# A change to a kernel

A Trainium2 kernel in raw Bass. Each change is traced through the code before it is run; then its result is given, and at the end why.

## The inputs

From the reference program:

~~~python
D_MODEL = 1024
BATCH = 1
SEQ = 1024
DEPTH = 1
DEC_BATCH = 8
DEC_SEQ = 4
PAST_LEN = 4096
PAGE_SIZE = 128
HEAD_DIM = 64
ATT_HEADS = 8
ATT_KV_HEADS = 2
ATT_REP = ATT_HEADS // ATT_KV_HEADS
CMP_BLOCK = 32
CMP_STRIDE = 16
CMP_HIDDEN = 64
SEL_BLOCK = 64
SEL_TOPN = 16
WINDOW = 512
SEL_Q_BLOCK = 64
WIN_Q_BLOCK = 128
N_BUCKETS = 32
MAX_DISTANCE = 128
SSD_HEADS = 8
SSD_HEAD_DIM = 64
SSD_GROUPS = 2
SSD_REP = SSD_HEADS // SSD_GROUPS
SSD_STATE = 64
SSD_CONV = 4
SSD_CHUNK = 128
D_ATT = ATT_HEADS * HEAD_DIM
D_SSD = SSD_HEADS * SSD_HEAD_DIM
D_MIX = D_ATT + D_SSD
D_KV = ATT_KV_HEADS * HEAD_DIM
D_CONV = D_SSD + 2 * SSD_GROUPS * SSD_STATE
D_FF = ((8 * D_MODEL // 3 + 255) // 256) * 256
OFF_KV = D_ATT
OFF_GATE = OFF_KV + 6 * D_KV
OFF_Z = OFF_GATE + 3 * ATT_HEADS
OFF_XBC = OFF_Z + D_SSD
OFF_DT = OFF_XBC + D_CONV
D_IN = OFF_DT + SSD_HEADS
RMS_EPS = 1e-6
SEL_FORCE = 1e30
kernel_name = 'hymba_nsa_ssd_step'
~~~

The reference program's inputs, by name, type and shape:

~~~text
x_prompt: float32 [1, 1024, 1024]
x_sample: float32 [8, 4, 1024]
cache_k_cmp: float32 [1, 320, 128, 2, 64]
cache_v_cmp: float32 [1, 320, 128, 2, 64]
cache_k_sel: float32 [1, 320, 128, 2, 64]
cache_v_sel: float32 [1, 320, 128, 2, 64]
cache_k_win: float32 [1, 8, 512, 2, 64]
cache_v_win: float32 [1, 8, 512, 2, 64]
state_conv: float32 [1, 8, 3, 768]
state_ssm: float32 [1, 8, 8, 64, 64]
page_table: int32 [8, 32]
norm_mix: float32 [1, 1024]
w_in: float32 [1, 1024, 2592]
q_norm: float32 [1, 64]
k_norm: float32 [1, 64]
cmp_pe: float32 [1, 2, 32, 64]
cmp_w1: float32 [1, 2, 32, 64, 64]
cmp_w2: float32 [1, 2, 64, 64]
rel_bias: float32 [32, 8]
conv_w: float32 [1, 4, 768]
conv_b: float32 [1, 768]
dt_bias: float32 [1, 8]
a_log: float32 [1, 8]
d_skip: float32 [1, 8]
ssd_norm: float32 [1, 512]
w_out: float32 [1, 1024, 1024]
norm_ffn: float32 [1, 1024]
w_gate: float32 [1, 1024, 2816]
w_up: float32 [1, 1024, 2816]
w_down: float32 [1, 2816, 1024]
~~~

## The kernel

This version passes the check below. Parts that the changes do not touch are left out, as marked.

~~~python
import math
from collections import deque, namedtuple
from contextlib import ExitStack, contextmanager
import numpy as np
import concourse.bass as bass
from concourse import mybir
from concourse.alu_op_type import AluOpType as ALU
ACT = mybir.ActivationFunctionType
AX = mybir.AxisListType
F32 = mybir.dt.float32
U32 = mybir.dt.uint32
I32 = mybir.dt.int32
P = 128
DM, SEQ, DB, DS, PAST, PAGE = 1024, 1024, 8, 4, 4096, 128
HD, NH, NG, REP = 64, 8, 2, 4
CSTRIDE, CHID, SELB, TOPN, WIN = 16, 64, 64, 15, 512
# ... lines 17 to 35 left out
HI, LO = 0, 1
# ... lines 37 to 60 left out
    at, out = 0, []
# ... lines 62 to 85 left out
def named(**values):
    return namedtuple("Named", list(values))(**values)
# ... lines 88 to 113 left out
        self.engine, self.sem, self.n = engine, sem, 0
# ... lines 115 to 125 left out
PIECE = TOK // 3
# ... lines 127 to 142 left out
        at = (g * REP + 2 * rp) * BCOPIES * BIASW + 127 - p0
        sp.dma_start(m.table[p0:p0 + BCOPIES, k % 2, :, SEQ - 256:SEQ],
                     bass.AP(m.negbias_dram.tensor, at, [[BIASW - 1, BCOPIES], [BCOPIES * BIASW, 2], [1, 256]])).then_inc(sem, 16)
def stage_project(nc, io, m):
# ... lines 147 to 164 left out
    CMP_BLOCKS = (6, 7)
    step = lambda kv, after: last_item[CMP_BLOCKS[kv]] + after
# ... lines 167 to 179 left out
    early = Region(nc, m.att_end, m.end)
# ... lines 181 to 237 left out
    FIRST_WIN = (SEQ - WIN) // P
# ... lines 239 to 242 left out
    with stage(nc, "x_loaded*3 raw_landed*3 first_landed*3 w_first w_hi w_ready x_root x_scaled x_turned u_whole u_hi u_ready projected taken_a "
# ... lines 244 to 279 left out
        with nc.Block() as block:
            @block.sync
            def _(sp):
# ... lines 283 to 296 left out
                def store_back(b, i):
                    which = blocks[b][1]
                    lo, hi = back_groups[i]
# ... lines 300 to 310 left out
                    if which in (4, 5):
                        lo0, lo, hi = lo, max(lo, FIRST_WIN), hi
# ... lines 313 to 386 left out
            def _(pe):
# ... lines 388 to 420 left out
                def turn_back(b, i):
# ... lines 422 to 428 left out
                    lo, hi = back_groups[i]
# ... lines 430 to 527 left out
            def _(act):
# ... lines 529 to 540 left out
                def w_hi(b, half):
# ... lines 542 to 549 left out
                def take_conv(i):
# ... lines 551 to 555 left out
                    bank, lo = m.bank[i % 4], 3 + p * PIECE
# ... lines 557 to 609 left out
                def copy_back(b, i):
                    k = n_back[b, i]
                    lo, hi = back_groups[i]
# ... lines 613 to 697 left out
            def _(pool):
                def w_lo(b):
# ... lines 700 to 726 left out
            def _(dve):
# ... lines 728 to 743 left out
                def u_lo(j):
                    r = slice(j * P, j * P + rows[j])
                    for h in range(2):
                        dve.wait_ge(s.u_hi, 2 * j + h + 1)
                        nc.vector.tensor_tensor(u[:, LO, 4 * h:4 * h + 4, r], ut_of(j)[:, 4 * h:4 * h + 4, 0:rows[j]],
                                                u[:, HI, 4 * h:4 * h + 4, r].bitcast(F32), ALU.subtract).then_inc(s.u_ready, 1)
                def w_lo_first(half):
                    dve.wait_ge(s.w_hi, half + 1)
                    nc.vector.tensor_tensor(wp[:, 0, LO, 4 * half:4 * half + 4, :], raw_of(half),
                                            wp[:, 0, HI, 4 * half:4 * half + 4, :].bitcast(F32),
                                            ALU.subtract).then_inc(s.w_first, 1)
# ... lines 755 to 768 left out
                def take(i):
# ... lines 770 to 781 left out
                    lo = 3 + p * PIECE
                    r = 64 if kind[b] == SMALL else P
                    nc.vector.tensor_copy(ev[0:r, slot_of[b], lo:lo + PIECE], m.bank[i % 4][0:r, 0:PIECE]).then_inc(s.taken_v, 1)
# ... lines 785 to 827 left out
                def keys_lo(b):
# ... lines 829 to 832 left out
                    nc.vector.scalar_tensor_tensor(m.kd[64:P, br, 1, :], src[64:P, :], -1.0, m.kd[64:P, br, 1, :].bitcast(F32),
                                                   ALU.mult, ALU.subtract).then_inc(s.keys_split, 1)
                def low_steps():
                    dve.wait_ge(s.copied_back, n_back[kind.index(SMALL), 2] + 1)
# ... lines 837 to 855 left out
                def normed(i):
# ... lines 857 to 877 left out
                    lo = 3 + p * PIECE
# ... lines 879 to 959 left out
def stage_ssd(nc, io, m):
# ... lines 961 to 1004 left out
    with stage(nc, "cmp_loaded padded zeroed db_ready sums_ready sums_taken ex_ready s0_turned s0_taken cm_ready cpad_ready diag_ready bm_ready "
# ... lines 1006 to 1008 left out
        with nc.Block() as block:
# ... lines 1010 to 1122 left out
            def _(act):
# ... lines 1124 to 1139 left out
                def take_out(b):
                    act.wait_ge(s.turned_out, b + 1)
                    nc.scalar.activation(hout[:, b, :, :, :].rearrange("p i g n -> p (i g n)"), m.bank[TURN][:, 0:256],
                                         ACT.Copy).then_inc(s.out_taken, 1)
# ... lines 1144 to 1196 left out
            def _(dve):
                chain = Chain(dve, s.dve_c)
                def prologue():
# ... lines 1200 to 1215 left out
                    nc.vector.tensor_tensor(sums_s[:, DIFF, :], sums_s[:, TOT, :], sums_s[:, AC, :],
                                            ALU.subtract).then_inc(s.sums_taken, 1)
# ... lines 1218 to 1314 left out
def stage_prompt_attention(nc, io, m):
# ... lines 1316 to 1373 left out
    with stage(nc, "gates_out gates_in tables q_loaded*2 q_split zeroed table_in*2 scored prepared exp_done rated scaled turned copied_v copied_a weighted o_taken dve_c pool_c") as s:
        def copied(engine, F):
            engine.wait_ge(s.copied_a if by_act[F] else s.copied_v, copies_before[F])
        with nc.Block() as block:
# ... lines 1378 to 1411 left out
            def _(pe):
                def scores(u, i):
# ... lines 1414 to 1419 left out
                    lo = (t + 1) * P - keys
# ... lines 1421 to 1466 left out
            def copy(engine, v, f):
                F = first_fill[v] + f
                engine.wait_ge(s.turned, F + 1)
                if F >= SLOTS_P:
                    engine.wait_ge(s.weighted, F - SLOTS_P + 1)
# ... lines 1472 to 1480 left out
            def region(n, keys):
# ... lines 1482 to 1506 left out
            def _(pool):
                chain = Chain(pool, s.pool_c)
                def split_queries(u):
# ... lines 1510 to 1517 left out
                    nc.gpsimd.tensor_tensor(part[:, LO, :, :], raw, part[:, HI, :, :].bitcast(F32),
                                            ALU.subtract).then_inc(s.q_split, 1)
# ... lines 1520 to 1628 left out
        _, u, sh, h = chunk
# ... lines 1630 to 1636 left out
def sample_attention(nc, io, m, w):
    c = m.c
    order, chunks = sample_order(), sample_chunks()
    at = {fill: f for f, fill in enumerate(order)}
# ... lines 1641 to 1657 left out
    with stage(nc, "zeroed q_placed turned copied_v copied_a used grouped w2_in win_k_in win_v_in shifted added hidden_done projected "
# ... lines 1659 to 1661 left out
        def copied(engine, f):
            engine.wait_ge(s.copied_a if ACT_FILLS[f] else s.copied_v, copies_before[f])
        def used(engine, *fill):
            engine.wait_ge(s.used, at[fill] + 1)
        def chunk_here(engine, chunk):
            n = chunk_at[chunk]
            engine.wait_ge(m.ring_landed[n % RING], 16 * (n // RING + 1))
        def ring(chunk):
            return ring_slot(m, chunk_at[chunk])
        with nc.Block() as block:
# ... lines 1672 to 1722 left out
            def _(pe):
                def turn(f):
# ... lines 1725 to 1729 left out
                    if kind == "comp":
                        u, q = hb, i
                        G = 2 * u + q // 4
                        pe.wait_ge(s.grouped, 2 * G + 2)
                        pieces = [(w.xr[:, G % 2, h, g * 512 + (q % 4) * P:g * 512 + (q % 4 + 1) * P], P)
                                  for g in range(NG) for h in range(2)]
                    elif kind == "keys":
# ... lines 1737 to 1739 left out
                        pieces = [(ring(chunk)[:, ((4 * sg + k) % 8) * P:((4 * sg + k) % 8 + 1) * P], P) for k in range(4)]
                    elif kind == "kc":
                        pe.wait_ge(s.k_normed, hb + 1)
                        pieces = [(w.kraw[:, hb, (4 * i + j) * P:(4 * i + j + 1) * P], P) for j in range(4)]
                    elif kind == "win":
                        pe.wait_ge(s.win_k_in, 16 * (hb + 1))
                        pieces = [(w.wk[:, i, j * P:(j + 1) * P], P) for j in range(4)]
                    elif i < 8:
                        pe.wait_ge(s.s_exp, 4 * hb + i // 2 + 1)
                        pieces = [(w.ss[:, DS + (4 * i + k) * P:DS + (4 * i + k + 1) * P], P) for k in range(4)]
                    elif i == 8:
                        pe.wait_ge(s.c_weights, hb + 1)
                        pe.wait_ge(s.w_exp, hb + 1)
                        pieces = [(w.pc[:, 0:P], P), (w.pc[:, P:2 * P], P), (w.sw[:, 0:P], P), (w.sw[:, P:2 * P], P)]
                    else:
                        pieces = [(w.sw[:, 2 * P:3 * P], P), (w.sw[:, 3 * P:4 * P], P), (w.sw[:, WIN:WIN + DS], DS),
# ... lines 1756 to 1759 left out
                def compress(f, u, q):
# ... lines 1761 to 1770 left out
                    mm.then_inc(s.used, 1)
# ... lines 1772 to 1782 left out
                def score_compressed(f, hb):
# ... lines 1784 to 1791 left out
                    mm.then_inc(s.used, 2)
# ... lines 1793 to 1802 left out
                def score(f, hb, j):
# ... lines 1804 to 1814 left out
                    mm.then_inc(s.used, 4)
                def score_window(f, hb):
# ... lines 1817 to 1822 left out
                    mm.then_inc(s.used, 4)
# ... lines 1824 to 1831 left out
                def weigh(f, hb, i):
# ... lines 1833 to 1850 left out
                    mm.then_inc(s.used, 1)
# ... lines 1852 to 1870 left out
            def copy(engine, f):
                kind, hb, i = order[f][:3]
                engine.wait_ge(s.turned, f + 1)
                if f >= SLOTS:
                    engine.wait_ge(s.used, f - SLOTS + 1)
# ... lines 1876 to 1886 left out
            def weights_turned(engine, i):
                engine.wait_ge(s.turned, at["weights", 0, i] + 1)
            @block.scalar
            def _(act):
                chain = Chain(act, s.act_c)
                def shift(u):
# ... lines 1893 to 1895 left out
                    nc.scalar.activation(w.up[0:CHID, :], m.bank[u % 2][CHID:P, 0:256], ACT.Copy).then_inc(s.shifted, 1)
                    nc.scalar.activation(w.up[CHID:P, :], m.bank[u % 2][0:CHID, 256:512], ACT.Copy).then_inc(s.shifted, 1)
# ... lines 1898 to 1925 left out
                def raw_scores(hb, j):
# ... lines 1927 to 1931 left out
                    nc.scalar.activation(w.ss[:, DS + j * 512:DS + (j + 1) * 512], m.bank[(j + 1) % 2][:, :],
                                         ACT.Copy).then_inc(s.raw_taken, 1)
# ... lines 1934 to 1968 left out
            def _(dve):
# ... lines 1970 to 2040 left out
                def block_mask():
                    chain(nc.vector.match_replace(w.left[:, :], w.top[:, 8:16], w.left[:, :], -1.0))
                    nc.vector.tensor_scalar(w.mask[:, :], w.left[:, 0:64], 0.0, NEG, ALU.is_ge, ALU.mult).then_inc(s.masked, 1)
# ... lines 2044 to 2165 left out
    w.left = sb("not_selected", [P, SCORES])
    w.top = sb("top", [P, 16])
# ... lines 2168 to 2176 left out
def stage_finish_mixer(nc, io, m):
# ... lines 2178 to 2195 left out
    with stage(nc, "o_loaded x_loaded*3 w_hi w_split w_split_pool turned mT_hi mT_ready mixed h_ready h_stored h_normed "
                   "h_turned u_whole u_sum u_hi u_split h_root h_rstd act_c h_early") as s:
        with nc.Block() as block:
# ... lines 2199 to 2227 left out
            def _(act):
                chain = Chain(act, s.act_c)
                def mix_hi(j, halves=range(2)):
                    for h in halves:
# ... lines 2232 to 2235 left out
                        nc.scalar.activation(mT[:, j % 2, HI, 4 * h:4 * h + 4, 0:rows[j]], mixed_T(j, h),
                                             ACT.Copy).then_inc(s.mT_hi, 1)
# ... lines 2238 to 2243 left out
                for k in range(KT):
# ... lines 2245 to 2248 left out
                    nc.scalar.activation(wo[:, HI, k, :], raw[:, k, :], ACT.Copy, scale=gain).then_inc(s.w_hi, 1)
                for j in range(n + 1):
                    if j + 1 < n:
                        mix_hi(j + 1)
                    if j >= 1:
                        i = j - 1
                        statistics(i)
                        for p in {5: range(7)}.get(i, ()):
                            act.wait_ge(s.u_sum, 5)
                            x_hi = m.u[0, PRODUCTS[p], HI]
                            nc.scalar.activation(x_hi[:, :, :], m.u_whole[0, PRODUCTS[p]][:, :, :], ACT.Copy).then_inc(s.u_hi, 1)
# ... lines 2260 to 2307 left out
            def _(pool):
                for k in SPLIT_BY_POOL:
                    pool.wait_ge(s.w_hi, k + 1)
                    nc.gpsimd.tensor_tensor(wo[:, LO, k, :], raw[:, k, :], wo[:, HI, k, :].bitcast(F32),
                                            ALU.subtract).then_inc(s.w_split_pool, 1)
            @block.vector
            def _(dve):
                def mix_lo(j, halves=range(2)):
                    for h in halves:
                        dve.wait_ge(s.mT_hi, 2 * j + h + 1)
                        nc.vector.tensor_tensor(mT[:, j % 2, LO, 4 * h:4 * h + 4, 0:rows[j]], mixed_T(j, h),
                                                mT[:, j % 2, HI, 4 * h:4 * h + 4, 0:rows[j]].bitcast(F32),
                                                ALU.subtract).then_inc(s.mT_ready, 1)
                for k in range(KT):
# ... lines 2322 to 2325 left out
                    dve.wait_ge(s.w_hi, k + 1)
                    if k < 4:
                        x_ = nc.vector.tensor_tensor(wo[:, LO, k, :], raw[:, k, :], wo[:, HI, k, :].bitcast(F32), ALU.subtract)
                    else:
                        x_ = nc.vector.scalar_tensor_tensor(wo[:, LO, k, :], raw[:, k, :], m.ssdg[:, k - 4:k - 3],
                                                            wo[:, HI, k, :].bitcast(F32), ALU.mult, ALU.subtract)
                    x_.then_inc(s.w_split, 1)
                for j in range(n + 1):
                    if j + 1 < n:
                        mix_lo(j + 1)
                    if j >= 1:
# ... lines 2337 to 2362 left out
                        for k in {4: range(5)}.get(i, ()):
# ... lines 2364 to 2368 left out
                        for p in {5: range(3), 6: range(3, 7)}.get(i, ()):
                            dve.wait_ge(s.u_hi, p + 1)
                            lo = m.u[0, PRODUCTS[p], LO]
                            nc.vector.tensor_tensor(lo[:, :, :], m.u_whole[0, PRODUCTS[p]][:, :, :], m.u[0, PRODUCTS[p], HI][:, :, :].bitcast(F32),
                                                    ALU.subtract).then_inc(s.u_split, 1)
FT = DFF // P
QUARTER = TOK // 4
PRODUCTS = (1, 3, 5, 4, 2, 6, 7)
U_WHOLE = {(0, 0): 2, (0, 1): 6, (1, 0): 7, (1, 1): 5}
U_SUMS = ((1, 2, 5, ALU.add), (3, 6, 5, ALU.subtract), (4, 7, 2, ALU.subtract), (6, 2, 6, ALU.add), (7, 7, 5, ALU.add))
W_SUMS = {1: ((0, 0), (1, 1), ALU.add), 5: ((0, 0), (0, 1), ALU.add), 2: ((1, 0), (1, 1), ALU.add),
          6: ((1, 0), (0, 0), ALU.subtract), 7: ((0, 1), (1, 1), ALU.subtract)}
SUM_AT = {i: k + 1 for k, (i, _, _, _) in enumerate(U_SUMS)}
W_PLAIN = {3: (0, 0), 4: (1, 1)}
# ... lines 2383 to 2399 stand in the diff
def g_block(i, p):
    return (i - 1) * PAIRS + p
def place_token_sums(nc, m, u0, u1_low, u1, u1_last):
    kh = KT // 2
    size = kh * QUARTER * 4
# ... lines 2405 to 2414 left out
    rest = [(i, part) for i in range(1, 8) for part in (HI, LO) if not (part == LO and i in (2, 5, 6, 7))]
    for k, (i, part) in enumerate(rest):
# ... lines 2417 to 2420 left out
def stage_ffn(nc, io, m):
# ... lines 2422 to 2425 left out
    top = Region(nc, m.gate_raw_end, m.end)
    up_raw = top("w_up_raw", [P, KT, 2 * P])
    raw = [m.gate_raw, up_raw]
    wp, w_whole = {}, {}
    for n in range(14):
        region = mid if n < 11 else top
        w_whole[n // 7, n % 7] = nc.alloc_sbuf_tensor_at(f"w_whole_{n}", [P, kh, P], F32, offset=region.at + kh * P * 4)
        wp[n // 7, n % 7] = region(f"w_sum_{n}", [P, 2, kh, P], F32R)
# ... lines 2434 to 2439 left out
    pairs = PAIRS
    last = pairs - 1
    odd_sum = top("s_6", [P, NC])
    cross_sum = nc.alloc_sbuf_tensor_at("s_1", [P, NC], F32, offset=c_low)
# ... lines 2444 to 2447 left out
    def piece(side, f_k):
# ... lines 2449 to 2455 left out
        return v if reg is None else reg * mul + v
    def over_pairs(engine, turn):
        turn((None, 0), True)
        with engine.Fori(0, pairs - 2) as t:
            turn((t, 1), True)
# ... lines 2461 to 2467 stand in the diff
            def _(sp):
                def load(t, side):
                    sp.dma_start(raw[side][:, :, :], sides[side][:, :, t, :].rearrange("p c o q -> p (c o) q")
                                 ).then_inc(s.landed[side], 16)
                def block_of(t, i):
                    b = g_block(i, t[1])
                    return slice(b, b + 1) if t[0] is None else bass.ds(t[0] + b, 1)
                def to_block(t, i, src):
                    return sp.dma_start(m.g_dram[:, block_of(t, i), :], src.unsqueeze(1))
                def store_rest(t, tg):
                    f = slice(2 * t[1], 2 * t[1] + 2) if t[0] is None else bass.ds(t[0] * 2 + 2 * t[1], 2)
                    return sp.dma_start(m.rest_dram[:, f, tg * NS // 2:(tg + 1) * NS // 2], e[:, tg, :, NC:2 * QUARTER])
                def store_first(t):
                    sp.wait_ge(s.g_ready, at(t, 8, 8))
                    to_block(t, 3, e[:, 0, 0, 0:NC]).then_inc(s.plain_stored, 16)
                    store_rest(t, 0).then_inc(s.plain_stored, 16)
                def store_second(t):
                    sp.wait_ge(s.g_ready, at(t, 8, 12))
                    to_block(t, 4, e[:, 1, 1, 0:NC]).then_inc(s.second_stored, 16)
                    store_rest(t, 1).then_inc(s.second_stored, 16)
                    sp.wait_ge(s.t_sum, at(t, 5, 3))
                    to_block(t, 5, e[:, 0, 0, 0:NC]).then_inc(s.s5_stored, 16)
# ... lines 2490 to 2492 left out
                    to_block(t, 7, e[:, 0, 1, 0:NC]).then_inc(s.first_stored, 16)
                    sp.wait_ge(s.t_sum, at(t, 5, 5))
                    to_block(t, 2, e[:, 1, 0, 0:NC]).then_inc(s.second_stored, 16)
                def turn(t, more):
                    if more:
                        following = slice(t[1] + 1, t[1] + 2) if t[0] is None else bass.ds(t[0] + t[1] + 1, 1)
                        sp.wait_ge(s.w_split, at(t, 14, 7))
# ... lines 2500 to 2510 stand in the diff
                load(slice(0, 1), 1)
                over_pairs(sp, turn)
                down_sync(sp, s, d)
            @block.scalar
            def _(act):
                def hi(t, side, p):
                    i = PRODUCTS[p]
                    if i in W_PLAIN:
                        if side == 0 and opening(t):
                            act.wait_ge(m.gate_in, 16)
                        if not opening(t):
                            act.wait_ge(s.landed[side], at(t, 16, 16 * side))
                            act.wait_ge(s.m_done, at(t, 28, 14 * side - 21 + p + 1))
                        elif side == 1:
                            act.wait_ge(s.landed[side], 16)
                        src = piece(side, W_PLAIN[i])
                    else:
                        act.wait_ge(s.w_sum, at(t, 10, 5 * side + [q for q in PRODUCTS if q in W_SUMS].index(i) + 1))
                        src = whole_w(side, p)
                    nc.scalar.activation(wp[side, p][:, HI, :, :], src, ACT.Copy).then_inc(s.w_hi, 1)
                def copy(t, side, tg, i):
                    n = 3 if i == 5 else 5
                    act.wait_ge(s.m_done, at(t, 28, 14 * side + 7 * tg + n))
                    act.wait_ge(s.c_done, at(t, 32, 16 * side + 8 * tg + (10 if i == 5 else 12)))
                    nc.scalar.activation((s5 if i == 5 else s2)[:, :], bank(tg, i), ACT.Copy).then_inc(s.copied, 1)
# ... lines 2536 to 2538 left out
                def u_hi(p):
# ... lines 2540 to 2544 left out
                    nc.scalar.activation(m.u[1, i, HI][:, :, :], m.u_whole[1, i][:, :, :], ACT.Copy).then_inc(s.u_hi, 1)
                def first_gate(t):
# ... lines 2547 to 2555 left out
                    hi(t, 1, 0)
                    hi(t, 1, 1)
                    copy(t, 0, 1, 2)
                    for p in range(2, 4):
                        hi(t, 1, p)
                    silu(t, 0)
                    for p in range(4, 7):
                        hi(t, 1, p)
                    silu(t, 1)
                def turn(t, more):
                    for side in range(2):
# ... lines 2567 to 2569 left out
                        for tg in range(2):
                            early, late = ((0, 1), (2, 3)) if tg == 0 else ((4,), (5, 6))
                            for ps, i in ((early, 5), (late, 2)):
                                if side == 0 or more:
                                    for p in ps:
                                        hi(t if side == 0 else (t[0], t[1] + 1), 1 - side, p)
                                copy(t, side, tg, i)
                                if side == 1 and tg == 1 and not more:
                                    step = 0 if i == 5 else 1
# ... lines 2579 to 2587 left out
            def _(pe):
                def turn(t):
                    for side in range(2):
                        for tg in range(2):
                            for p, i in enumerate(PRODUCTS):
# ... lines 2593 to 2602 left out
                                mm.then_inc(s.m_done, 1)
# ... lines 2604 to 2614 left out
            def _(dve):
                def w_sum(t, side, p):
# ... lines 2617 to 2621 left out
                    if not opening(t):
                        dve.wait_ge(s.m_done, at(t, 28, 14 * side - 21 + p + 1))
                    nc.vector.tensor_tensor(whole_w(side, p), piece(side, a), piece(side, b), op).then_inc(s.w_sum, 1)
                def w_lo(t, side, p):
                    i = PRODUCTS[p]
                    dve.wait_ge(s.w_hi, at(t, 14, 7 * side + p + 1))
                    src = piece(side, W_PLAIN[i]) if i in W_PLAIN else whole_w(side, p)
                    nc.vector.tensor_tensor(wp[side, p][:, LO, :, :], src, wp[side, p][:, HI, :, :].bitcast(F32),
                                            ALU.subtract).then_inc(s.w_split, 1)
# ... lines 2631 to 2639 left out
                def u_lo(p):
                    i = PRODUCTS[p]
                    dve.wait_ge(s.u_hi, p + 1)
                    nc.vector.tensor_tensor(m.u[1, i, LO][:, :, :], m.u_whole[1, i][:, :, :],
                                            m.u[1, i, HI][:, :, :].bitcast(F32), ALU.subtract).then_inc(s.u_split, 1)
                def one_set(t, side, tg, work):
                    base = lambda n: at(t, 32, 16 + 16 * side + 8 * tg + n)
                    multiplied = lambda n: dve.wait_ge(s.m_done, at(t, 28, 14 * side + 7 * tg + n))
# ... lines 2648 to 2663 left out
                    if gate and not opening(t):
                        dve.wait_ge((s.s5_stored, s.second_stored)[tg], at(t, (16, 48)[tg], 0))
                    done(0)
                    dve.wait_ge(s.g_ready, at(t, 8, 4) if gate else at(t, 8, 4 * tg + 4))
                    combine(d1[:, :], bank(tg, 1), s5[:, :], ALU.subtract)
# ... lines 2669 to 2673 left out
                    combine(d2[:, :], bank(tg, 1), s2[:, :], ALU.subtract)
# ... lines 2675 to 2694 left out
                def token_sums(t):
                    a11, a12, a21, a22 = [e[:, tg, i, 0:NC] for tg in range(2) for i in range(2)]
                    dve.wait_ge(s.g_ready, at(t, 8, 12))
                    nc.vector.tensor_tensor(cross_sum[:, :], a11, a22, ALU.add).then_inc(s.t_sum, 1)
                    nc.vector.tensor_tensor(odd_sum[:, :], a21, a11, ALU.subtract).then_inc(s.t_sum, 1)
                    dve.wait_ge(s.plain_stored, at(t, 32, 32))
# ... lines 2701 to 2703 left out
                    nc.vector.tensor_tensor(a12, a12, a22, ALU.subtract).then_inc(s.t_sum, 1)
                    nc.vector.tensor_tensor(a21, a21, a22, ALU.add).then_inc(s.t_sum, 1)
                def turn(t, more):
                    for side in range(2):
                        w = []
                        if side == 0 or more:
                            w = weights(t if side == 0 else (t[0], t[1] + 1), 1 - side)
                        plans = [w[:4], w[4:5], w[5:6], w[6:7], []], [w[7:9], w[9:10], w[10:11], w[11:], []]
                        if side == 0 and opening(t):
                            us = [lambda k=k: u_sum(k) for k in range(POOL_SUMS, 5)]
                            ul = [lambda p=p: u_lo(p) for p in range(7)]
                            plans = ([ul[:1], [us[0], ul[1]], [us[1], ul[2]], ul[3:4], ul[4:5]],
                                     [ul[5:], w[:4], w[4:7], w[7:9], w[9:]])
# ... lines 2717 to 2723 stand in the diff
                            one_set(t, side, tg, plans[tg])
                nc.vector.memset(d1[:, 0:1], 0.0).then_inc(s.c_done, 16)
                nc.vector.memset(d2[:, 0:1], 0.0).then_inc(s.g_ready, 4)
                for f in weights((None, 0), 0):
                    f()
                over_pairs(dve, turn)
                down_vector(nc, dve, s, d, lambda: token_sums((None, last)))
# ... lines 2731 to 2773 stand in the diff
            sp.wait_ge(s.second_stored, 48 * PAIRS)
            sp.wait_ge(s.s5_stored, 16 * PAIRS)
            sp.wait_ge(s.first_stored, 48 * PAIRS)
            sp.dma_start(d.rest_x[:, :, :], d.rest_dram[:, :, :]).then_inc(s.rest_in, 16)
        elif what == "rest_h":
            for k in range(2):
# ... lines 2780 to 2789 stand in the diff
        sp.dma_start(d.yp[r:r + inside, cols], d.y[0:inside, a, q, cols]).then_inc(s.y_stored, 16)
        if inside < P:
            sp.dma_start(d.ys[0:P - inside, cols], d.y[inside:P, a, q, cols]).then_inc(s.y_stored, 16)
    def stores(n, a, c):
# ... lines 2794 to 2848 stand in the diff
        for w in W_OF_STEP[j][1:]:
            down_w_hi(nc, act, s, d, w)
def down_tensor(nc, pe, s, d):
    pe.wait_ge(s.c_done, 16 + 32 * PAIRS - 5)
# ... lines 2853 to 2865 stand in the diff
                pe.wait_ge(s.drained, DRAINED[tile - len(D_BANKS)])
            for a, b in TERMS:
                mm = nc.tensor.matmul(d.bank[D_BANKS[tile % len(D_BANKS)]][:, :], g[a][:, q * P:(q + 1) * P], w[b][:, :],
                                      start=p == 0 and (a, b) == TERMS[0], stop=p == PAIRS - 1 and (a, b) == TERMS[-1])
# ... lines 2870 to 2877 stand in the diff
                mm = nc.tensor.matmul(d.bank[D_REST_BANKS[c]][0:rows, :], d.rest[:, 2 * p + r, 0:rows], part[:, :],
                                      start=first and rows > NS, stop=final and rows > NS)
        mm.then_inc(s.used, 1)
def down_w_sum(nc, dve, s, d, w):
# ... lines 2882 to 2902 stand in the diff
                dve.wait_ge(s.tile_done, 3 * n + q + 1)
            else:
                dve.wait_ge(s.used, PAIRS * (n + 1))
            got = d.bank[D_BANKS[(4 * n + q) % len(D_BANKS)]][:, :]
            for a, c, op in D_INTO[DOWN[n]]:
                y = d.y[:, a, q, c * NC:(c + 1) * NC]
                nc.vector.tensor_tensor(y, y, got, op).then_inc(s.drained, 1)
    def rest_out(c, count):
        part, low = d.rest_y[0:NS, c * NC:(c + 1) * NC], d.rest_low[0:NS, :]
        dve.wait_ge(s.rest_low, count)
        dve.wait_ge(s.rest_h_in, 32)
        nc.vector.tensor_tensor(low, low, part, ALU.add).then_inc(s.rest_sum, 1)
        dve.wait_ge(s.rest_sum, count)
        nc.vector.tensor_tensor(part, d.bank[D_REST_BANKS[c]][0:NS, :], low, ALU.add).then_inc(s.rest_y, 1)
    def sum_of_step(j):
        for w in W_OF_STEP[j] if j < D_STEPS else ():
            if len(W_TILES[w][1]) == 3:
                down_w_sum(nc, dve, s, d, w)
    sum_of_step(2)
    sum_of_step(3)
    for j in range(2, D_STEPS):
        if j == 4:
            last_token_sums()
        if j == 9:
# ... lines 2927 to 2936 stand in the diff
        for w in W_OF_STEP[j][1:]:
            down_w_lo(nc, dve, s, d, w)
        sum_of_step(j + 2)
    drains(len(DOWN) - 1)
class Region:
    def __init__(self, nc, start, end):
        self.nc, self.at, self.end = nc, start, end
    def __call__(self, name, shape, dtype=F32):
        size = int(np.prod(shape[1:])) * (2 if dtype == mybir.dt.bfloat16 else 4)
        t = self.nc.alloc_sbuf_tensor_at(name, list(shape), dtype, offset=self.at)
        self.at += -(-size // 32) * 32
        assert self.at <= self.end, (name, self.at, self.end)
        return t
class Memory:
    def __init__(self, nc):
# ... lines 2952 to 2971 left out
        self.g_dram = nc.dram_tensor("g_sums", (P, 7 * PAIRS, NC), F32, kind="Internal").ap()
# ... lines 2973 to 2999 left out
        self.mix_start = end - (NT + 1) * DM * 4
        self.work_end = self.mix_start - 8960
        self.mix = nc.alloc_sbuf_tensor_at("mix", [P, NT + 1, DM], F32, offset=self.mix_start)
# ... lines 3003 to 3054 left out
~~~

## The check

Each version is built for the chip and then run in the instruction-level simulator with its race detector on. The run must end, and the outputs must be finite and agree with the reference within bounds. A version can fail by a data race, a semaphore race, a deadlock, NaN or inf, wrong values, a read of memory that it has not written, or a refusal by the build. The simulator fills memory that was never written with NaN and refuses most reads of bytes that still belong to an earlier tile.

## Change 1, to the kernel above

~~~diff
--- before.py
+++ after.py
@@ -2383,17 +2383,18 @@
 POOL_SUMS = 3
 NC = DM // 2
 PAIRS = FT // 2
-DOWN = (3, 5, 2, 4, 1, 6, 7)
+DOWN = (5, 3, 2, 4, 1, 6, 7)
 D_STEPS = len(DOWN) * PAIRS
-D_SLOTS, D_EARLY = 8, 4
+G_SLOTS, W_SLOTS, D_EARLY = 6, 10, 4
 D_W = {1: ((0, 0), (1, 1), ALU.add), 2: ((0, 0),), 3: ((0, 1), (1, 1), ALU.subtract), 4: ((1, 0), (0, 0), ALU.subtract), 5: ((1, 1),),
        6: ((0, 0), (0, 1), ALU.add), 7: ((1, 0), (1, 1), ALU.add)}
-D_REST = {5: ((1, 1), (0, 1)), 2: ((0, 0), (1, 0))}
+D_REST = {3: ((0, 1), (1, 1)), 2: ((0, 0), (1, 0))}
+D_ADDED_AT = {3: 3, 2: 3, 4: 4, 1: 5, 6: 5, 7: 5}
 D_INTO = {1: ((0, 0, ALU.add), (1, 1, ALU.add)), 2: ((1, 0, ALU.add), (1, 1, ALU.subtract)), 3: ((0, 1, ALU.add), (1, 1, ALU.add)),
           4: ((0, 0, ALU.add), (1, 0, ALU.add)), 5: ((0, 0, ALU.subtract), (0, 1, ALU.add)), 6: ((1, 1, ALU.add),), 7: ((0, 0, ALU.add),)}
 D_BANKS, D_REST_BANKS = (6, 0, 7, 1, 3, 2), (4, 5)
-W_TILES = [(j, D_W[DOWN[j // PAIRS]] if k == 0 else D_REST[DOWN[j // PAIRS]][1:])
-           for j in range(D_STEPS) for k in range(2 if DOWN[j // PAIRS] in D_REST else 1)]
+D_TILES = {i: [D_W[i]] + [(piece,) for piece in D_REST.get(i, ()) if (piece,) != D_W[i]] for i in DOWN}
+W_TILES = [(j, pieces) for j in range(D_STEPS) for pieces in D_TILES[DOWN[j // PAIRS]]]
 W_OF_STEP = [[w for w, (j, _) in enumerate(W_TILES) if j == step] for step in range(D_STEPS)]
 SUMS_BEFORE = [sum(len(pieces) == 3 for _, pieces in W_TILES[:w]) for w in range(len(W_TILES) + 1)]
 DRAINED = [sum(len(D_INTO[DOWN[k // 4]]) for k in range(tile + 1)) for tile in range(4 * len(DOWN))]
@@ -2461,7 +2462,7 @@
         turn((None, last), False)
     with stage(nc, "landed*2 w_sum w_hi w_split u_sum u_sum_pool u_hi u_split m_done copied c_done silu_done g_ready "
                    "t_sum plain_stored s5_stored first_stored second_stored "
-                   f"g_in*{D_SLOTS} right_in*{PAIRS} left_in*{PAIRS} rest_in rest_h_in h_in wd_sum wd_hi wd_lo gd_hi gd_lo "
+                   f"g_in*{G_SLOTS} w_in*{4 * PAIRS} rest_in rest_h_in h_in*2 wd_sum wd_hi wd_lo gd_hi gd_lo "
                    "used tile_done drained rest_hi rest_split rest_low rest_sum rest_y y_stored") as s:
         with nc.Block() as block:
             @block.sync
@@ -2500,11 +2501,12 @@
                         load(following, 0)
                         sp.wait_ge(s.w_split, at(t, 14, 14))
                         load(following, 1)
+                    if not more:
+                        sp.wait_ge(s.s5_stored, 16 * last)
+                        sp.wait_ge(s.m_done, 28 * pairs - 7)
+                        down_first_loads(sp, s, d)
                     store_first(t)
                     if not more:
-                        sp.wait_ge(s.m_done, 28 * pairs - 7)
-                        sp.wait_ge(s.plain_stored, 32 * last)
-                        down_first_loads(sp, s, d)
                         sp.wait_ge(s.m_done, 28 * pairs)
                         down_second_loads(sp, s, d)
                     store_second(t)
@@ -2717,7 +2719,6 @@
                         if side == 1 and more:
                             plans[1][4].append(lambda: token_sums(t))
                         if side == 1 and not more:
-                            plans[1][1] = [lambda j=j: down_w_sum(nc, dve, s, d, j) for j in range(2)]
                             plans[1][2], plans[1][3] = [[lambda f=f, j=j: f(nc, dve, s, d, j) for f in (down_w_lo, down_g_lo)]
                                                         for j in range(2)]
                         for tg in range(2):
@@ -2731,43 +2732,53 @@
 def place_down(nc, m, early_end, low_at, io):
     early, late = Region(nc, m.base_end, early_end), Region(nc, early_end, m.end)
     g_x, g_lo, g_hi, w_x, w_lo, w_hi = [], [], [], [], [], []
-    for k in range(D_SLOTS):
-        region = early if k < D_EARLY else late
-        for name, x, lo, hi in (("g", g_x, g_lo, g_hi), ("w", w_x, w_lo, w_hi)):
+    for name, slots, x, lo, hi in (("g", G_SLOTS, g_x, g_lo, g_hi), ("w", W_SLOTS, w_x, w_lo, w_hi)):
+        for k in range(slots):
+            region = early if k < D_EARLY else late
             x.append(nc.alloc_sbuf_tensor_at(f"{name}d_whole_{k}", [P, NC], F32, offset=region.at))
             lo.append(region(f"{name}d_lo_{k}", [P, NC], F32R))
             hi.append(region(f"{name}d_hi_{k}", [P, NC], F32R))
-    right = [(early if p < 6 else late)(f"w_right_{p}", [P, 2, NC]) for p in range(PAIRS)]
+    w = {(1, 1): [early(f"w_22_{p}", [P, NC]) for p in range(PAIRS)]}
+    w[0, 1] = [late(f"w_12_{p}", [P, NC]) for p in range(PAIRS)]
     rest = late("rest_parts", [P, FT, 2 * NS], F32R)
     rest_x = late("rest_whole", [P, FT, NS])
     y = late("y_sums", [P, 2, 4, DM])
-    left = [late(f"w_left_{p}", [P, 2, NC]) for p in range(PAIRS)]
+    for r in range(2):
+        w[r, 0] = [late(f"w_{r + 1}1_{p}", [P, NC]) for p in range(PAIRS)]
     rest_y = late("rest_y", [P, DM])
     rest_low = nc.alloc_sbuf_tensor_at("rest_low", [P, NC], F32, offset=low_at)
-    return named(g_x=g_x, g_lo=g_lo, g_hi=g_hi, w_x=w_x, w_lo=w_lo, w_hi=w_hi, w=(left, right), rest=rest, rest_x=rest_x, y=y,
+    return named(g_x=g_x, g_lo=g_lo, g_hi=g_hi, w_x=w_x, w_lo=w_lo, w_hi=w_hi, w=w, rest=rest, rest_x=rest_x, y=y,
                  rest_y=rest_y, rest_low=rest_low, bank=m.bank, g_dram=m.g_dram, rest_dram=m.rest_dram, h_dram=io.h_dram,
                  wd=io.w_down.rearrange("o (f p) n -> p (o f) n", p=P), yp=io.y_prompt.rearrange("o n c -> (o n) c"),
                  ys=io.y_sample.rearrange("b t c -> (b t) c"))
 def rest_rows(k):
     return slice(2 * QUARTER * k + NC, 2 * QUARTER * (k + 1))
-def down_load_right(sp, s, d, p):
-    sp.dma_start(d.w[1][p][:, :, :], d.wd[:, 2 * p:2 * p + 2, NC:DM]).then_inc(s.right_in[p], 16)
+def w_number(piece, p):
+    return (2 * piece[0] + piece[1]) * PAIRS + p
+def down_load_w(sp, s, d, piece, p):
+    r, c = piece
+    sp.dma_start(d.w[piece][p][:, :], d.wd[:, 2 * p + r, c * NC:(c + 1) * NC]).then_inc(s.w_in[w_number(piece, p)], 16)
 def down_load_g(sp, s, d, j):
     i, p = DOWN[j // PAIRS], j % PAIRS
-    sp.dma_start(d.g_x[j % D_SLOTS][:, :], d.g_dram[:, g_block(i, p), :]).then_inc(s.g_in[j % D_SLOTS], 16)
+    sp.dma_start(d.g_x[j % G_SLOTS][:, :], d.g_dram[:, g_block(i, p), :]).then_inc(s.g_in[j % G_SLOTS], 16)
 def down_first_loads(sp, s, d):
     for j in range(D_EARLY):
-        down_load_right(sp, s, d, j)
+        down_load_w(sp, s, d, (1, 1), j)
         down_load_g(sp, s, d, j)
-    for p in range(D_EARLY, 6):
-        down_load_right(sp, s, d, p)
+    for p in range(D_EARLY, PAIRS):
+        down_load_w(sp, s, d, (1, 1), p)
 def down_second_loads(sp, s, d):
-    for j in range(D_EARLY, D_SLOTS):
+    for j in range(D_EARLY, G_SLOTS):
         down_load_g(sp, s, d, j)
-        down_load_right(sp, s, d, j + 2)
-    down_load_right(sp, s, d, 10)
 def down_sync(sp, s, d):
-    later = ["rest"] + [("h", a, q) for a in range(2) for q in range(4)] + ["rest_h"] + [("left", p) for p in range(PAIRS)]
+    top = [("h", 0, q) for q in range(4)]
+    bottom = [("h", 1, q) for q in range(4)]
+    w = lambda r, c, p: ("w", (r, c), p)
+    later = ["rest"]
+    for q in range(4):
+        later += [top[q], w(0, 1, 2 * q), w(0, 1, 2 * q + 1)]
+    later += [w(0, 1, p) for p in range(8, PAIRS)] + bottom
+    later += [w(r, 0, p) for p in range(PAIRS) for r in range(2)] + ["rest_h"]
     def one_of(what):
         if what == "rest":
             sp.wait_ge(s.plain_stored, 32 * PAIRS)
@@ -2780,10 +2791,9 @@
                 sp.dma_start(d.rest_y[k * NS // 2:(k + 1) * NS // 2, :], d.h_dram[rest_rows(k), :]).then_inc(s.rest_h_in, 16)
         elif what[0] == "h":
             r = 2 * QUARTER * what[1] + P * what[2]
-            sp.dma_start(d.y[:, what[1], what[2], :], d.h_dram[r:r + P, :]).then_inc(s.h_in, 16)
+            sp.dma_start(d.y[:, what[1], what[2], :], d.h_dram[r:r + P, :]).then_inc(s.h_in[what[1]], 16)
         else:
-            p = what[1]
-            sp.dma_start(d.w[0][p][:, :, :], d.wd[:, 2 * p:2 * p + 2, 0:NC]).then_inc(s.left_in[p], 16)
+            down_load_w(sp, s, d, what[1], what[2])
     def store(a, c, q):
         r, cols = 2 * QUARTER * a + P * q, slice(c * NC, (c + 1) * NC)
         inside = min(P, SEQ - r)
@@ -2794,55 +2804,57 @@
         for q in range(4):
             sp.wait_ge(s.drained, DRAINED[4 * n + q])
             store(a, c, q)
-    for j in range(D_SLOTS, D_STEPS):
-        sp.wait_ge(s.used, j - D_SLOTS + 1)
-        if j == D_SLOTS + 2:
-            sp.wait_ge(s.plain_stored, 32 * PAIRS)
+    for j in range(G_SLOTS, D_STEPS):
+        sp.wait_ge(s.used, j - G_SLOTS + 1)
+        if j == PAIRS - 1:
+            sp.wait_ge(s.s5_stored, 16 * PAIRS)
         down_load_g(sp, s, d, j)
-        if later:
-            one_of(later.pop(0))
-        if j == 33:
+        for what in later[:2]:
+            one_of(what)
+        later = later[2:]
+        if j == 31:
             stores(1, 0, 1)
         if j == 45:
             sp.wait_ge(s.rest_y, 2)
             sp.dma_start(d.yp[rest_rows(0), :], d.rest_y[0:NS // 2, :]).then_inc(s.y_stored, 16)
             sp.dma_start(d.ys[NS // 2:NS, :], d.rest_y[NS // 2:NS, :]).then_inc(s.y_stored, 16)
-        if j == 55:
+        if j == 53:
             stores(3, 1, 0)
     stores(5, 1, 1)
     stores(6, 0, 0)
     sp.wait_ge(s.y_stored, 16 * 20)
 def down_w_slot(engine, s, w):
-    if w >= D_SLOTS:
-        engine.wait_ge(s.used, W_TILES[w - D_SLOTS][0] + 1)
+    if w >= W_SLOTS:
+        engine.wait_ge(s.used, W_TILES[w - W_SLOTS][0] + 1)
 def down_piece(engine, s, d, piece, p):
-    r, c = piece
-    engine.wait_ge((s.left_in, s.right_in)[c][p], 16)
-    return d.w[c][p][:, r, :]
+    engine.wait_ge(s.w_in[w_number(piece, p)], 16)
+    return d.w[piece][p][:, :]
 def down_w_hi(nc, act, s, d, w):
     step, pieces = W_TILES[w]
     if len(pieces) == 3:
         act.wait_ge(s.wd_sum, SUMS_BEFORE[w] + 1)
-        src = d.w_x[w % D_SLOTS][:, :]
+        src = d.w_x[w % W_SLOTS][:, :]
     else:
         down_w_slot(act, s, w)
         src = down_piece(act, s, d, pieces[0], step % PAIRS)
-    nc.scalar.activation(d.w_hi[w % D_SLOTS][:, :], src, ACT.Copy).then_inc(s.wd_hi, 1)
+    nc.scalar.activation(d.w_hi[w % W_SLOTS][:, :], src, ACT.Copy).then_inc(s.wd_hi, 1)
 def down_g_hi(nc, act, s, d, j):
-    act.wait_ge(s.g_in[j % D_SLOTS], 16 * (j // D_SLOTS + 1))
-    nc.scalar.activation(d.g_hi[j % D_SLOTS][:, :], d.g_x[j % D_SLOTS][:, :], ACT.Copy).then_inc(s.gd_hi, 1)
+    act.wait_ge(s.g_in[j % G_SLOTS], 16 * (j // G_SLOTS + 1))
+    nc.scalar.activation(d.g_hi[j % G_SLOTS][:, :], d.g_x[j % G_SLOTS][:, :], ACT.Copy).then_inc(s.gd_hi, 1)
 def down_scalar(nc, act, s, d):
     def rest_copy(c):
-        act.wait_ge(s.used, PAIRS * (DOWN.index((2, 5)[c]) + 1))
+        act.wait_ge(s.used, PAIRS * (DOWN.index((2, 3)[c]) + 1))
         if c == 0:
             act.wait_ge(s.rest_y, 1)
         nc.scalar.activation(d.rest_low[0:NS, :], d.bank[D_REST_BANKS[c]][NS:2 * NS, :], ACT.Copy).then_inc(s.rest_low, 1)
     for j in range(2, D_STEPS):
+        if j == D_EARLY:
+            act.wait_ge(s.m_done, 28 * PAIRS)
         if j == 9:
             act.wait_ge(s.rest_in, 16)
             nc.scalar.activation(d.rest[:, :, 0:NS], d.rest_x[:, :, :], ACT.Copy).then_inc(s.rest_hi, 1)
-        if j in (30, 41):
-            rest_copy(1 if j == 30 else 0)
+        if j in (26, 38):
+            rest_copy(1 if j == 26 else 0)
         for w in W_OF_STEP[j][:1]:
             down_w_hi(nc, act, s, d, w)
         down_g_hi(nc, act, s, d, j)
@@ -2853,13 +2865,14 @@
     pe.wait_ge(s.copied, 8 * PAIRS)
     for j in range(D_STEPS):
         n, p = divmod(j, PAIRS)
-        g, w0 = (d.g_hi[j % D_SLOTS], d.g_lo[j % D_SLOTS]), W_OF_STEP[j][0]
+        g, w0 = (d.g_hi[j % G_SLOTS], d.g_lo[j % G_SLOTS]), W_OF_STEP[j][0]
         if j == PAIRS:
             pe.wait_ge(s.c_done, 16 + 32 * PAIRS)
+        if D_REST.get(DOWN[n]) and p == 0:
             pe.wait_ge(s.rest_split, 1)
         pe.wait_ge(s.wd_lo, w0 + 1)
         pe.wait_ge(s.gd_lo, j + 1)
-        w = d.w_hi[w0 % D_SLOTS], d.w_lo[w0 % D_SLOTS]
+        w = d.w_hi[w0 % W_SLOTS], d.w_lo[w0 % W_SLOTS]
         for q in range(4):
             tile = 4 * n + q
             if p == 0 and tile >= len(D_BANKS):
@@ -2870,8 +2883,9 @@
             if p == PAIRS - 1 and q < 3:
                 mm.then_inc(s.tile_done, 1)
         for k, (r, c) in enumerate(D_REST.get(DOWN[n], ())):
-            pe.wait_ge(s.wd_lo, w0 + k + 1)
-            whi, wlo = d.w_hi[(w0 + k) % D_SLOTS], d.w_lo[(w0 + k) % D_SLOTS]
+            at = W_OF_STEP[j][k + len(W_OF_STEP[j]) - 2]
+            pe.wait_ge(s.wd_lo, at + 1)
+            whi, wlo = d.w_hi[at % W_SLOTS], d.w_lo[at % W_SLOTS]
             first, final = p == 0 and k == 0, p == PAIRS - 1 and k == 1
             both = [(2 * NS, whi), (NS, wlo)]
             for rows, part in both if first else both[::-1]:
@@ -2882,21 +2896,21 @@
     step, (a, b, op) = W_TILES[w]
     down_w_slot(dve, s, w)
     a, b = down_piece(dve, s, d, a, step % PAIRS), down_piece(dve, s, d, b, step % PAIRS)
-    nc.vector.tensor_tensor(d.w_x[w % D_SLOTS][:, :], a, b, op).then_inc(s.wd_sum, 1)
+    nc.vector.tensor_tensor(d.w_x[w % W_SLOTS][:, :], a, b, op).then_inc(s.wd_sum, 1)
 def down_w_lo(nc, dve, s, d, w):
     step, pieces = W_TILES[w]
     dve.wait_ge(s.wd_hi, w + 1)
-    src = d.w_x[w % D_SLOTS][:, :] if len(pieces) == 3 else down_piece(dve, s, d, pieces[0], step % PAIRS)
-    nc.vector.tensor_tensor(d.w_lo[w % D_SLOTS][:, :], src, d.w_hi[w % D_SLOTS][:, :].bitcast(F32), ALU.subtract).then_inc(s.wd_lo, 1)
+    src = d.w_x[w % W_SLOTS][:, :] if len(pieces) == 3 else down_piece(dve, s, d, pieces[0], step % PAIRS)
+    nc.vector.tensor_tensor(d.w_lo[w % W_SLOTS][:, :], src, d.w_hi[w % W_SLOTS][:, :].bitcast(F32), ALU.subtract).then_inc(s.wd_lo, 1)
 def down_g_lo(nc, dve, s, d, j):
     dve.wait_ge(s.gd_hi, j + 1)
-    nc.vector.tensor_tensor(d.g_lo[j % D_SLOTS][:, :], d.g_x[j % D_SLOTS][:, :], d.g_hi[j % D_SLOTS][:, :].bitcast(F32),
+    nc.vector.tensor_tensor(d.g_lo[j % G_SLOTS][:, :], d.g_x[j % G_SLOTS][:, :], d.g_hi[j % G_SLOTS][:, :].bitcast(F32),
                             ALU.subtract).then_inc(s.gd_lo, 1)
 def down_vector(nc, dve, s, d, last_token_sums):
     def drains(n):
-        if n == 0:
-            dve.wait_ge(s.h_in, 16 * 8)
-        else:
+        if n < 2:
+            dve.wait_ge(s.h_in[n], 16 * 4)
+        if n > 0:
             dve.wait_ge(s.drained, DRAINED[4 * n - 1])
         for q in range(4):
             if q < 3:
@@ -2927,10 +2941,10 @@
             dve.wait_ge(s.rest_hi, 1)
             nc.vector.tensor_tensor(d.rest[:, :, NS:2 * NS], d.rest_x[:, :, :], d.rest[:, :, 0:NS].bitcast(F32),
                                     ALU.subtract).then_inc(s.rest_split, 1)
-        if j > PAIRS and j % PAIRS == (3 if DOWN[j // PAIRS] in D_REST else 6):
+        if j > PAIRS and j % PAIRS == D_ADDED_AT[DOWN[j // PAIRS]]:
             drains(j // PAIRS - 1)
-        if j in (31, 42):
-            rest_out(1 if j == 31 else 0, 1 if j == 31 else 2)
+        if j in (27, 39):
+            rest_out(1 if j == 27 else 0, 1 if j == 27 else 2)
         for w in W_OF_STEP[j][:1]:
             down_w_lo(nc, dve, s, d, w)
         down_g_lo(nc, dve, s, d, j)
~~~

### Trace

1. The hunks, in order.
- Constants: `DOWN` becomes (5,3,2,4,1,6,7). `D_SLOTS` 8 becomes `G_SLOTS` 6 and `W_SLOTS` 10. `D_REST` moves from product 5 to product 3. `D_ADDED_AT` and `D_TILES` are new.
- Stage semaphores: `w_in*44` replaces `right_in` and `left_in`; `g_in` has 6; `h_in` has 2.
- SP `turn`: the first down loads move ahead of `store_first`, with a wait on `s5_stored`.
- DVE plan: two early `down_w_sum` calls go.
- `place_down`: the weights lie as separate [P, 512] pieces.
- `down_sync`: new load order, and the wait at `D_SLOTS + 2` is replaced.
- Slot helpers and ACT: new moduli, an `m_done` wait at j = 4, rest copies at 26 and 38.
- PE: moduli, a `rest_split` wait per rest product, the `at` index.
- DVE: `h_in[n]`, drains by `D_ADDED_AT`, `rest_out` at 27 and 39.

2. Sizes. DFF = 2816, FT = 22, PAIRS = 11, D_STEPS = 77. Slots: 16 × 4096 = 65536 B before and after. The early region holds 4 + 4 slots both times (32768 B). Its weights go from 6 × 4096 = 24576 B to 11 × 2048 = 22528 B. The late region still has 8 slots. Its right-column weights go from 5 × 4096 = 20480 to 11 × 2048 = 22528 B, and the left ones stay 45056 B. So late grows by 2048 B. `early_end` and `m.end` are set in lines left out, so the total cannot be formed, and nothing printed shows a refusal.

3. Semaphores of the stage: 2 + 12 + 5 + 6 + 44 + 9 + 9 = 87. The Trainium skill (overview page) gives 256 per NeuronCore, so this count alone is no trouble.

4. Is block 5 in DRAM stored before it is read? `down_first_loads` reads g blocks of product 5, pairs 0 to 3, after `s5_stored >= 160`, ten pairs of stores. The second loads take pairs 4 and 5. In `down_sync`, j = 6 to 9 take pairs 6 to 9, and j = 10 first waits for `16 * PAIRS` = 176. Covered.

5. Block 3, from j = 11, lost its explicit `plain_stored` wait. `later[0]` is "rest", handled at j = 6 on the same SP queue, and it waits `plain_stored, 32 * PAIRS` = 352. SP therefore cannot issue j = 11 before that. The suspicion falls.

6. Tile numbering. Product 5: `D_W[5]` = ((1,1),), one tile per step, so w = 0..10 for steps 0..10. Product 3: the sum tile plus ((0,1),) and ((1,1),), three tiles per step, so step 11 + k owns w = 11+3k, 12+3k, 13+3k. Step 11 has 11, 12, 13; step 15 has 23, 24, 25. Product 2: ((0,0),) and ((1,0),), two per step.

7. The PE index `W_OF_STEP[j][k + len(W_OF_STEP[j]) - 2]`: length 3 gives tiles 1 and 2, the pieces (0,1) and (1,1); length 2 gives 0 and 1. It matches the `D_REST` order.

8. Does the slot reuse leave progress possible? `down_w_slot` for w >= 10 waits `s.used >= W_TILES[w - 10][0] + 1`, and PE increments `used` once at the end of each step. DVE first issues sums for steps 2 and 3 (none for product 5), then at the end of iteration j `sum_of_step(j + 2)`.
- DVE j = 9: step 11, w = 11, `W_TILES[1]` is step 1, needs used >= 2.
- j = 10: w = 14, step 4, used >= 5.
- j = 11: w = 17, step 7, used >= 8.
- j = 12: w = 20, `W_TILES[10]` is step 10, used >= 11.
- j = 13: w = 23, `W_TILES[13]` is step 11, used >= 12.

9. What does PE need to finish step 11? There n = 1 and p = 0, tiles 4 to 7. `if p == 0 and tile >= len(D_BANKS)` holds for tiles 6 and 7: `pe.wait_ge(s.drained, DRAINED[tile - len(D_BANKS)])`. `DRAINED[0]` = `len(D_INTO[5])` = 2 and `DRAINED[1]` = 4. The `used` increment of step 11 comes after these tiles and after the rest matmuls. So used = 12 requires drained >= 4.

10. Who raises `drained`, and when? The printed increments are all in `drains(n)` on DVE. The call is guarded by `j > PAIRS and j % PAIRS == D_ADDED_AT[DOWN[j // PAIRS]]`. For j = 12 and 13, `DOWN[1]` = 3 and `D_ADDED_AT[3]` = 3, while j % 11 is 1 and 2, so no drain. The first is at j = 14 (14 % 11 = 3), calling `drains(0)`.

11. The order on DVE is: iteration 13 body (w_lo of 17, g_lo of 13, w_lo of 18 and 19), then `sum_of_step(15)`, then iteration 14 with `drains(0)`. The sum for w = 23 waits on used >= 12. PE has finished steps 0 to 10 (used = 11) and stands at tile 6 of step 11 for drained >= 2. DVE cannot reach `drains(0)` until used is 12. The two hold each other. VectorE is a strict FIFO queue by the Trainium skill (PSUM page, Engine vs sequencer instructions), so the later drain cannot overtake the blocked sum.

12. Can another source meet either wait? `used` rises only at the end of a PE step, and PE executes its steps in program order. `last_token_sums` at j = 4 raises `t_sum`, not `drained`. The final `drains(6)` comes after the loop. ACT at j = 14 only needs `used` values for w = 21 and 22, at most `W_TILES[12]`, again step 11, used >= 12; it blocks on the same count. No escape.

13. Is the knot inherited? Before, product 5 at place 1 had two single tiles and no sums, with 8 slots: step 15 had w = 19 and 20, and its first wait on step 11 lay after the j = 14 drain. With three tiles per step and sums issued two steps ahead, the wait now falls before the drain.

14. Other places, briefly. `h_in[0]` gets four increments of 16 for the top rows at j = 6, 8, 10 and 12 (positions 1, 4, 7 and 10 of `later`); those SP iterations need used >= 1, 3, 5 and 7, all reachable. The early `m_done` wait on ACT covers its late-region slots. No unordered pair shows in the printed lines before the stall.

15. Forecast. The circular wait is certain on every schedule: DVE on used >= 12, PE on drained >= 2. Space in the late region is only a possibility resting on unseen lines. The change should end in a deadlock in the down projection at step 11.

Verdict before the run: it deadlocks (chance of passing: 4 in 100).

### Result

The version deadlocked.

~~~text
DeadlockException: Deadlock detected!
simulate(): machine quiescent with 25 timeline(s) still parked — deadlock:
  core 0 I-14857: parked on SemWait { wait: SyncWait { sync_type: semaphore, id: 171, ant_name: Some("used_0"), wait_mode: sem_ge_imm, wait_value: Some(12), wait_reg: None }, receive_overhead_ns: 0 }
  core 0 I-15390: parked on SemWait { wait: SyncWait { sync_type: semaphore, id: 171, ant_name: Some("used_0"), wait_mode: sem_ge_imm, wait_value: Some(12), wait_reg: None }, receive_overhead_ns: 4 }
  core 0 I-16760: parked on SemWait { wait: SyncWait { sync_type: semaphore, id: 173, ant_name: Some("drained_0"), wait_mode: sem_ge_imm, wait_value: Some(2), wait_reg: None }, receive_overhead_ns: 29 }
  core 0 I-18578: parked on SemWait { wait: SyncWait { sync_type: semaphore, id: 171, ant_name: Some("used_0"), wait_mode: sem_ge_imm, wait_value: Some(12), wait_reg: None }, receive_overhead_ns: 11 }
[cut]
~~~

## Trying a fix

Steps 8 to 12 found it: `drained_0` at 2 is PE's tile 6; `used_0` at 12 includes DVE's sum for tile 23 (engines unnamed, message cut). `drains(0)` must precede `sum_of_step(15)`; moving only its place keeps slots and order.

~~~diff
--- before.py
+++ after.py
@@ -2390,5 +2390,5 @@
        6: ((0, 0), (0, 1), ALU.add), 7: ((1, 0), (1, 1), ALU.add)}
 D_REST = {3: ((0, 1), (1, 1)), 2: ((0, 0), (1, 0))}
-D_ADDED_AT = {3: 3, 2: 3, 4: 4, 1: 5, 6: 5, 7: 5}
+D_ADDED_AT = {3: 2, 2: 3, 4: 4, 1: 5, 6: 5, 7: 5}
 D_INTO = {1: ((0, 0, ALU.add), (1, 1, ALU.add)), 2: ((1, 0, ALU.add), (1, 1, ALU.subtract)), 3: ((0, 1, ALU.add), (1, 1, ALU.add)),
           4: ((0, 0, ALU.add), (1, 0, ALU.add)), 5: ((0, 0, ALU.subtract), (0, 1, ALU.add)), 6: ((1, 1, ALU.add),), 7: ((0, 0, ALU.add),)}
~~~

`drains(0)` now runs at j = 13, needing used 11 and `h_in[0]` 64, both reachable without step 11. PE then finishes step 11 and frees tile 23's slot. Later product 3 sums wait on a step four back, and product 2 has no sums before its drain. No memory is added, and the build already reached simulation. The main risk is a race or left-out dependency that the stall hid. Chance of passing: 86 in 100.

The patched version passed the check.

The run confirms that `drains(0)` at j = 13 breaks the cycle and that the rest completes without a reported race; it was not run on a chip. The patch cures the fault and adds no wait. What changes is the order: DVE now runs `drains(0)` before the low parts of step 13, not of step 14. The printed code shows no second place to mend.

## Why change 1 failed

The rule comes from the code: a slot wait must not stand, on the engine that also drains, ahead of the drain that the awaited step needs. Before the change, product 5's lack of sums at place 1 kept `sum_of_step` from waiting there, so `drains(0)` at j = 14 was early enough.

A chip would hang too: the waits are unsatisfiable, which the Trainium skill's debugging page lists as a cause of hangs, and VectorE's queue is strict FIFO.

The trace in hindsight. Steps 8 to 11 decided it, and they hold. Step 12's ACT wait at 12 fits a second parked entry.

Step 14 is false: "at j = 6, 8, 10 and 12". With two items per step, positions 1, 4, 7 and 10 fall at j = 6, 8, 9 and 11. "used >= 1, 3, 5 and 7" is therefore 1, 3, 4 and 6. The finding is untouched.

Step 2 left the late region's total open because its bounds are left out; since the version was simulated, the build accepted the space. Step 14's claim that no unordered pair shows was not tested beyond the stall by the first run; the patched version ran to the end with the race detector on and passed.

To carry over. When a change reorders products, adds tiles per step or alters slot counts, compute the step each look-ahead slot wait needs. Then check every drain this step depends on: one that the waiting engine issues must stand ahead of the wait, and one on another engine must be reachable without what this wait holds back.
